# A change to a kernel

A Trainium2 kernel in Tile. Each change is traced through the code before it is run; then its result is given, and at the end why.

## The inputs

From the reference program:

~~~python
D_MODEL = 1024
BATCH = 1
SEQ = 256
DEPTH = 1
CHUNK = 64
Q_BLOCK = 128
EPS = 1e-6
ROPE_THETA = 10000.0
DA_HEADS = 4
DA_HEAD_DIM = 64
DA_V_DIM = 2 * DA_HEAD_DIM
DA_QK_WIDTH = DA_HEADS * 2 * DA_HEAD_DIM
DA_WIDTH = DA_HEADS * DA_V_DIM
HG_HEADS = 4
HG_KEY_DIM = 128
HG_V_DIM = 128
HG_WIDTH = HG_HEADS * HG_KEY_DIM
N_BRANCHES = 2
IN_SPLITS = [DA_QK_WIDTH, DA_QK_WIDTH, DA_WIDTH,
             HG_WIDTH, HG_WIDTH, HG_HEADS * HG_V_DIM, HG_HEADS * HG_V_DIM,
             D_MODEL, D_MODEL]
IN_COLS = sum(IN_SPLITS)
N_EXPERTS = 32
TOP_K = 4
D_EXPERT = D_MODEL
SWIGLU_LIMIT = 7.0
SWIGLU_ALPHA = 1.702
MOE_BLOCK = 256
kernel_name = "hybrid_diffattn_hgrn2_moe_block"
_drawn_inputs = setup_inputs
def setup_inputs(seed: int = 0) -> dict:
    key = jax.random.key(seed)
    ks = jax.random.split(key, 32)
    nrm = lambda k, shape, s: jax.random.normal(k, shape, jnp.float32) * s
    gain = lambda k, shape: 1.0 + 0.05 * jax.random.normal(k, shape, jnp.float32)
    L, D, E = DEPTH, D_MODEL, N_EXPERTS
    return {
        "x": nrm(ks[0], (BATCH, SEQ, D), 1.0),
        "c": nrm(ks[1], (BATCH, D), 1.0),
        "w_mod": nrm(ks[2], (L, D, 6 * D), 0.5 * D ** -0.5),
        "b_mod": nrm(ks[3], (L, 6 * D), 0.02),
        "norm_pre_mix": gain(ks[4], (L, D)),
        "norm_post_mix": gain(ks[5], (L, D)),
        "w_in": nrm(ks[6], (L, D, IN_COLS), D ** -0.5),
        "da_lambda_q1": nrm(ks[7], (L, DA_HEAD_DIM), 0.1),
        "da_lambda_k1": nrm(ks[8], (L, DA_HEAD_DIM), 0.1),
        "da_lambda_q2": nrm(ks[9], (L, DA_HEAD_DIM), 0.1),
        "da_lambda_k2": nrm(ks[10], (L, DA_HEAD_DIM), 0.1),
        "da_subln": gain(ks[11], (L, DA_V_DIM)),
        "hg_lb_logits": nrm(ks[12], (L + 1, HG_WIDTH), 0.1),
        "hg_norm": gain(ks[13], (L, HG_V_DIM)),
        "w_branch_a": nrm(ks[14], (L, DA_WIDTH, D), DA_WIDTH ** -0.5),
        "w_branch_b": nrm(ks[15], (L, HG_HEADS * HG_V_DIM, D), (HG_HEADS * HG_V_DIM) ** -0.5),
        "w_out": nrm(ks[16], (L, D, D), D ** -0.5),
        "norm_pre_ffn": gain(ks[17], (L, D)),
        "norm_post_ffn": gain(ks[18], (L, D)),
        "router_w": nrm(ks[19], (L, D, E), D ** -0.5),
        "router_b": nrm(ks[20], (L, E), 0.01),
        "w_gate_up": nrm(ks[21], (L, E, D, 2 * D_EXPERT), D ** -0.5),
        "b_gate_up": nrm(ks[22], (L, E, 2 * D_EXPERT), 0.02),
        "w_down": nrm(ks[23], (L, E, D_EXPERT, D), D_EXPERT ** -0.5),
        "b_down": nrm(ks[24], (L, E, D), 0.02),
    }
def setup_inputs(seed=0):
    import zlib
    import numpy as np
    out = dict(_drawn_inputs(seed))
    spreads = {}
    factors = {'da_lambda_q1': 2.699,
     'da_lambda_k1': 3.796,
     'da_lambda_q2': 8.0,
     'da_lambda_k2': 7.882,
     'hg_lb_logits': 5.893,
     'norm_post_ffn': 3.997,
     'router_b': 3.634,
     'b_gate_up': 8.0,
     'b_down': 8.0}
    for name, (base, spread) in spreads.items():
        noise = np.random.default_rng([zlib.crc32(name.encode()), seed]).standard_normal(out[name].shape)
        drawn = base * np.exp(spread * noise) if base else spread * noise
        out[name] = __import__('jax').numpy.asarray(drawn.astype(out[name].dtype))
    for name, factor in factors.items():
        out[name] = (out[name] * factor).astype(out[name].dtype)
    return out
~~~

## The kernel

This version passes the check below. Parts that the changes do not touch are left out, as marked.

~~~python
import math
from collections import deque
from contextlib import ExitStack, nullcontext
import numpy as np
import concourse.bass as bass
import concourse.tile as tile
from concourse import mybir
from concourse.masks import make_identity
from concourse._compat import with_exitstack
F32 = mybir.dt.float32
F32R = mybir.dt.float32r
BF16 = mybir.dt.bfloat16
I32 = mybir.dt.int32
AF = mybir.ActivationFunctionType
ALU = mybir.AluOpType
AX = mybir.AxisListType
ET = mybir.EngineType
PSUM = bass.MemoryType.PSUM
P = 128
D = 1024
S = 256
KD = D // P
NT = S // P
NE = 32
TOPK = 4
DFF = 1024
H = 4
EPS = 1e-6
LIMIT = 7.0
ALPHA = 1.702
LAMBDA_INIT = 0.8 - 0.6 * math.exp(0.0)
CH = 64
U = 32
CA = 96
KI = (4, 8)
EB = 2
GB = 4
BIG = 3.0e38
NA = 16
NM = 2
LASTS = 27
NEG = float(np.finfo(np.float32).min)
@with_exitstack
def kernel_body(ctx, tc, a, out):
    nc = tc.nc
    const = ctx.enter_context(tc.tile_pool(name="const", bufs=1, side="left"))
    arena = ctx.enter_context(tc.tile_pool(name="arena", bufs=1, side="left"))
    small = ctx.enter_context(tc.tile_pool(name="small", bufs=4, side="left"))
    lctx = ExitStack()
    late = lctx.enter_context(tc.tile_pool(name="late", bufs=1, side="right"))
    psa = ctx.enter_context(tc.tile_pool(name="psa", bufs=4, space=PSUM))
    psb = ctx.enter_context(tc.tile_pool(name="psb", bufs=2, space=PSUM))
    psc = ctx.enter_context(tc.tile_pool(name="psc", bufs=2, space=PSUM))
    def bank(pool, *shape):
        t = pool.tile([P, 512], F32, name="bank")
        if not shape:
            return t
        if len(shape) == 2:
            return t[:, : shape[0] * shape[1]].rearrange("p (a b) -> p a b", b=shape[1])
        return t[:, : shape[0]]
    piece = lambda i, dt=F32: (arena if i < NA else mo).tile([P, 2048], dt, name="piece", tag=f"ar{i}", bufs=1)
    held = {}
    def ar(i):
        if i not in held:
            held[i] = piece(i)
        return held[i]
    slots = deque()
    def use(*pieces):
        slots.clear()
        slots.extend(pieces)
    def chunk(src, *shape):
        v = part(spot(), 0, *shape)
        nc.sync.dma_start(v, src)
        return v
    def spot():
        slots.rotate(-1)
        return piece(slots[-1])
    def part(t, off, *shape):
        t = ar(t) if isinstance(t, int) else t
        v = t[:, off : off + int(np.prod(shape))]
        if len(shape) == 2:
            return v.rearrange("p (a b) -> p a b", b=shape[1])
        if len(shape) == 3:
            return v.rearrange("p (a b c) -> p a b c", b=shape[1], c=shape[2])
        return v
    ordered = {}
    def seq(engine, f):
        with tc.issue_after(ordered[engine].ins) if engine in ordered else nullcontext():
            ordered[engine] = f()
    V, A, T, G_ = "vector", "scalar", "tensor", "gpsimd"
    now = lambda engine, f: f()
    parts = deque((11, 12, 13))
    def split(v, n, m, order=False):
        hi = late.tile([P, 2048], F32R, name="hi", bufs=3).rearrange("p (a b) -> p a b", b=m)
        (seq if order else now)(A, lambda: nc.scalar.copy(hi, v))
        lo = piece(parts[0], F32R).rearrange("p (a b) -> p a b", b=m)
        parts.rotate(-1)
        (seq if order else now)(V, lambda: nc.vector.tensor_tensor(lo, v, hi.bitcast(F32), ALU.subtract))
        return hi, lo
    def split_between(v, m, before):
        hi = late.tile([P, 2048], F32R, name="hi", bufs=3).rearrange("p (a b) -> p a b", b=m)
        lo = piece(parts[0], F32R).rearrange("p (a b) -> p a b", b=m)
        parts.rotate(-1)
        for i in range(2):
            before(i)
            h = slice(2 * i, 2 * i + 2)
            seq(A, lambda: nc.scalar.copy(hi[:, h], v[:, h]))
            seq(V, lambda: nc.vector.tensor_tensor(lo[:, h], v[:, h], hi[:, h].bitcast(F32), ALU.subtract))
        return hi, lo
    def mm3(out, lhs, rhs, start, stop):
        (ah, al), (bh, bl) = lhs, rhs
        nc.tensor.matmul(out, ah, bh, start=start, stop=False, skip_group_check=True)
        nc.tensor.matmul(out, ah, bl, start=False, stop=False, skip_group_check=True)
        return nc.tensor.matmul(out, al, bh, start=False, stop=stop, skip_group_check=True)
    rows = lambda ap, r0, n: ap[r0 : r0 + n * P, :].rearrange("(k p) n -> p k n", p=P)
    as_rows = lambda ap: ap.rearrange("(r q) -> r q", q=P)
    one_row = lambda ap: ap.rearrange("(o q) -> o q", o=1)
    x = const.tile([P, NT, D], F32, name="x")
    nc.sync.dma_start(x, a["x"].rearrange("(t p) d -> p t d", p=P))
    crow = late.tile([KD, P], F32, name="crow")
    nc.sync.dma_start(crow, as_rows(a["c"]))
    vec = late.tile([P, P], F32, name="vec")
# ... lines 123 to 125 left out
    def mod_loads(h, between=()):
        ws, between = [], list(between)
        for i in range(KD // 2):
            w = part(piece(slots.popleft()), 0, 2, 2, 512)
            for m in range(2):
                nc.sync.dma_start(w[:, m], rows(a["w_mod"], 2 * P * i, 2)[:, :, 512 * (2 * m + h) : 512 * (2 * m + h + 1)])
                for r0, r1, n in between[:2]:
                    nc.sync.dma_start(vec[r0:r1], as_rows(a[n]))
                del between[:2]
            ws.append(w)
        return ws
    use(1, 4, 5, 6)
    mods = mod_loads(0, vec_rows)
    ident = const.tile([P, P], F32, name="ident")
    make_identity(nc, ident)
    mhalf = const.tile([P, 8], F32, name="mhalf")
    nc.gpsimd.memset(mhalf, -0.5)
    ones = late.tile([P, P], F32, name="ones")
    nc.gpsimd.memset(ones, 1.0)
    lower = late.tile([P, P], F32, name="lower")
    nc.gpsimd.affine_select(out=lower, in_=ones, pattern=[[1, P]], compare_op=ALU.is_gt, fill=0.0,
                            base=0, channel_multiplier=-1)
    iota = const.tile([P, S + CA], F32, name="iota")
    nc.gpsimd.iota(iota, pattern=[[1, S + CA]], base=1, channel_multiplier=0, allow_small_or_imprecise_dtypes=True)
    xn2 = const.tile([P, NT, D], F32, name="xn2")
    acc = const.tile([P, NT, D], F32, name="acc")
    gw2 = const.tile([P, KD], F32, name="gw2")
    s2 = late.tile([P, D], F32, name="s2")
    bgu = const.tile([96, 2 * DFF], BF16, name="bgu")
    sel = const.tile([96, NE], BF16, name="sel")
    cols = late.tile([P, P], F32, name="cols")
    modc = const.tile([P, 32], F32, name="modc")
    sa1 = late.tile([P, KD], F32, name="sa1")
    sa2 = const.tile([P, KD], F32, name="sa2")
    posm = const.tile([P, NT, NE], F32, name="posm")
    gates = const.tile([P, NT, NE], F32, name="gates")
    counts = const.tile([1, NE + 1], I32, name="counts")
# ... lines 163 to 167 left out
    def rot(n, *shape):
        t, off, size, bufs = {"t0": (4, 0, 512, 2), "t1": (4, 1024, 512, 2), "t2": (5, 0, 512, 2), "at": (5, 1024, 256, 2)}[n]
        turn[n] = (turn.get(n, -1) + 1) % bufs
        return part(t, off + size * turn[n], *shape)
    def rstd_of(ss, n, dim):
        v = small.tile([P, 8], F32, name="rs_v")[:, :n]
        r = small.tile([P, 8], F32, name="rs_r")[:, :n]
        nc.vector.tensor_scalar(v, ss, 1.0 / dim, EPS, ALU.mult, ALU.add)
        nc.gpsimd.tensor_tensor(r, v, mhalf[:, :n], ALU.pow)
        return r
    def square_mean(junk, v, ms):
        return nc.scalar.activation(junk, v, AF.Square, scale=D**-0.5, accum_out=ms)
    def rstd_of_halves(ms, order=False):
        v = small.tile([P, 1], F32, name="rh_v")
        r = small.tile([P, 1], F32, name="rh_r")
        (seq if order else now)(V, lambda: nc.vector.scalar_tensor_tensor(v, ms[:, 0:1], EPS, ms[:, 1:2], ALU.add, ALU.add))
        nc.gpsimd.tensor_tensor(r, v, mhalf[:, 0:1], ALU.pow)
        return r
    pt = bank(psb, KD)
    nc.tensor.transpose(pt, crow, ident[0:KD, 0:KD])
    csil = late.tile([P, KD], F32, name="csil")
    first = nc.scalar.activation(csil, pt, AF.Sigmoid)
    nc.vector.tensor_tensor(csil, pt, csil, ALU.mult)
    csx = late.tile([P, KD, 32], F32, name="csx")
    nc.vector.tensor_copy(csx, csil.unsqueeze(2).to_broadcast([P, KD, 32]))
    ssx = late.tile([P, NT], F32, name="ssx")
# ... lines 194 to 200 left out
    def mod_part(pm, i, w):
        for j in range(4):
            last = nc.tensor.matmul(pm[32 * j : 32 * j + 32], csx[:, 2 * i + j % 2], w[:, j // 2, j % 2], start=i == 0, stop=i == KD // 2 - 1)
        return last
    def mod_half(h, pm):
        m = late.tile([P, 512], F32, name="modrow")
        seq(A, lambda: nc.scalar.copy(m, pm))
        ptm = bank(psb, 4, P)
        for i in range(4):
            seq(T, lambda: nc.tensor.transpose(ptm[:, i], m[:, i * P : (i + 1) * P], ident))
        src = ptm.rearrange("p i (m k r) -> p k m i r", m=2, k=2)[..., 0]
        of_half = lambda v: v.rearrange("p (m k) -> p m k", m=2)[:, :, 4 * h : 4 * h + 4]
        seq(V, lambda: nc.vector.tensor_tensor(of_half(modc[:, 0:16]), src[:, 0], of_half(b_sh1_sc1), ALU.add))
        seq(V, lambda: nc.vector.tensor_tensor(of_half(modc[:, 0:16]), of_half(modc[:, 0:16]), src[:, 1], ALU.add))
        ks = slice(4 * h, 4 * h + 4)
        seq(V, lambda: nc.vector.scalar_tensor_tensor(sa1[:, ks], sc1[:, ks], 1.0, npm[:, ks], ALU.add, ALU.mult))
    def transposed_cols(src, kp, pool):
        ph = bank(pool, 2, S)
        for k in range(2):
            for t in range(NT):
                nc.tensor.transpose(ph[:, k, t * P : (t + 1) * P], src[:, t, (2 * kp + k) * P : (2 * kp + k + 1) * P], ident)
        return ph
    hTh, hTl = (part(piece(i, F32R), 0, KD, S) for i in (14, 15))
    def normed(kp, ph, engine):
        f = late.tile([P, 512], F32, name="f", bufs=2).rearrange("p (k s) -> p k s", k=2)
        for i in range(2):
            ki = slice(2 * kp + i, 2 * kp + i + 1)
            if engine is A:
                seq(A, lambda: nc.scalar.activation(f[:, i], ph[:, i], AF.Identity, bias=sh1[:, ki], scale=sa1[:, ki]))
            else:
                seq(V, lambda: nc.vector.tensor_scalar(f[:, i], ph[:, i], sa1[:, ki], sh1[:, ki], ALU.mult, ALU.add))
        return f
    def normed_split(kp, f):
        ks = slice(2 * kp, 2 * kp + 2)
        seq(A, lambda: nc.scalar.copy(hTh[:, ks], f))
        seq(V, lambda: nc.vector.tensor_tensor(hTl[:, ks], f, hTh[:, ks].bitcast(F32), ALU.subtract))
    def win_chunk(i, kh):
        return chunk(rows(a["w_in"], 512 * kh, 4)[:, :, 512 * i : 512 * (i + 1)], 4, 512)
    def win_half(i, kh, order=False):
        return split(win_chunk(i, kh), 4, 512, order)
    def win(i, order=False):
        return [win_half(i, kh, order) for kh in range(2)]
    def proj(w):
        pp = [bank(psa) for t in range(NT)]
        for kh, (wh, wl) in enumerate(w):
            for t in range(NT):
                ts = slice(t * P, (t + 1) * P)
                for k in range(4):
                    K = 4 * kh + k
                    mm3(pp[t], (hTh[:, K, ts], hTl[:, K, ts]), (wh[:, k], wl[:, k]), K == 0, K == KD - 1)
        return pp
    def proj_T(pp, kh, w, hs=range(H), ks=range(4)):
        wh, wl = w
        for h in hs:
            hs = slice(h * P, (h + 1) * P)
            for k in ks:
                K = 4 * kh + k
                last = mm3(pp[h // 2][:, h % 2], (wh[:, k, hs], wl[:, k, hs]), (hTh[:, K], hTl[:, K]), K == 0 and h % 2 == 0, K == KD - 1)
        return last
# ... lines 260 to 267 left out
    subs = late.tile([P, 1], F32, name="subs")
    seq(V, lambda: nc.vector.tensor_scalar(subs, cols[:, 88:89], 1.0 - LAMBDA_INIT, None, ALU.mult))
    lbm = late.tile([P, H], F32, name="lbm")
    seq(V, lambda: nc.vector.tensor_tensor(lbm, cols[:, 80:84], cols[:, 84:88], ALU.max))
    lbd = late.tile([P, 2, H], F32, name="lbd")
    seq(V, lambda: nc.vector.tensor_tensor(lbd[:, 0], cols[:, 80:84], lbm, ALU.subtract))
    seq(V, lambda: nc.vector.tensor_tensor(lbd[:, 1], cols[:, 84:88], lbm, ALU.subtract))
    lbe = late.tile([P, 2, H], F32, name="lbe")
    seq(A, lambda: nc.scalar.activation(lbe, lbd, AF.Exp))
    lb = late.tile([P, H], F32, name="lb")
    olb = late.tile([P, H], F32, name="olb")
# ... lines 279 to 311 left out
    lamv = late.tile([P, 4, 64], F32, name="lamv")
    for i, n in enumerate(("da_lambda_q1", "da_lambda_q2", "da_lambda_k1", "da_lambda_k2")):
        nc.sync.dma_start(lamv[:, i], one_row(a[n]).to_broadcast([P, 64]))
    rope = late.tile([P, 2, NT, 64], F32, name="rope")
    nc.sync.dma_start(rope[:, 0], a["rope_cos"].rearrange("(t p) d -> p t d", p=P))
    nc.sync.dma_start(rope[:, 1], a["rope_sin"].rearrange("(t p) d -> p t d", p=P))
    rw = late.tile([P, KD, NE], F32, name="rw")
    nc.sync.dma_start(rw, a["router_w"].rearrange("(k p) e -> p k e", p=P))
    rb = late.tile([P, NE], F32, name="rb")
# ... lines 321 to 323 left out
    selr = late.tile([96, NE], F32, name="selr")
# ... lines 325 to 329 left out
    def vec_sum(c0, rest):
        ga = home("s8", D)
        def step(kk):
            w = chunk(rows(a["w_mod"], kk * 2 * P, 2)[:, :, c0 : c0 + D], 2, D)
            for k in range(2):
                c = csil[:, 2 * kk + k : 2 * kk + k + 1]
                if kk + k:
                    nc.vector.scalar_tensor_tensor(ga, w[:, k], c, ga, ALU.mult, ALU.add)
                else:
                    nc.vector.tensor_scalar(ga, w[:, k], c, None, ALU.mult)
        def last():
            if rest is gate1:
                return gate1(ga)
            pc = bank(psb, KD)
            for k in range(KD):
                nc.tensor.matmul(pc[:, k : k + 1], ga[:, k * P : (k + 1) * P], ones[:, 0:1], start=True, stop=True)
            rest(pc)
        return [lambda kk=kk: step(kk) for kk in range(KD // 2)] + [last]
    def rows_of(v, pool):
        banks = [bank(pool) for n in range(2)]
        for k in range(KD):
            nc.tensor.matmul(banks[k // 4][:, k % 4 * P : (k % 4 + 1) * P], v[:, k : k + 1].to_broadcast([P, P]), ident, start=True, stop=True)
        return banks
    sh2, sc2 = modc[:, 16:24], modc[:, 24:32]
    gw1 = home("s4", D)
    def shift(pc):
        nc.vector.tensor_tensor(sh2, pc, b_sh2, ALU.add)
    def scale(pc):
        nc.vector.tensor_tensor(sc2, pc, b_sc2, ALU.add)
        nc.vector.scalar_tensor_tensor(sa2, sc2, 1.0, npf, ALU.add, ALU.mult)
    def gate2(pc):
        nc.vector.tensor_tensor(gw2, pc, b_g2, ALU.add)
        nc.vector.tensor_tensor(gw2, gw2, npost2, ALU.mult)
    brow = late.tile([P, 512], F32, name="modrow")
    def gate1(ga):
        for n in range(2):
            ns = slice(512 * n, 512 * (n + 1))
            nc.vector.tensor_tensor(ga[32 * n : 32 * n + 1, ns], ga[32 * n : 32 * n + 1, ns], brow[32 * n : 32 * n + 1], ALU.add)
            pg = bank(psb)
            nc.tensor.matmul(pg, ones, ga[:, ns], start=True, stop=True)
            nc.vector.tensor_tensor(gw1[:, ns], pg, gw1[:, ns], ALU.mult)
    def gate1_loads():
        nc.sync.dma_start(gw1, one_row(a["norm_post_mix"]).to_broadcast([P, D]))
        for n in range(2):
            nc.sync.dma_start(brow[32 * n : 32 * n + 1], one_row(a["b_mod"][2 * D + 512 * n : 2 * D + 512 * (n + 1)]))
    side = deque(vec_sum(3 * D, shift) + vec_sum(4 * D, scale) + vec_sum(5 * D, gate2) + vec_sum(2 * D, gate1))
    def aside(n):
        for _ in range(min(n, len(side))):
            side.popleft()()
    def roped(w, dst):
        pp = proj(w)
        for t in range(NT):
# ... lines 382 to 394 left out
    cm = late.tile([P, P], F32, name="cm")
# ... lines 396 to 421 left out
    lamp = late.tile([P, 2, 64], F32, name="lamp")
    nc.vector.tensor_tensor(lamp, lamv[:, 0:2], lamv[:, 2:4], ALU.mult)
    lams = late.tile([P, 4], F32, name="lams")
    nc.vector.tensor_reduce(lams[:, 0:2], lamp, AX.X, ALU.add)
    lame = late.tile([P, 4], F32, name="lame")
    nc.scalar.activation(lame[:, 0:2], lams[:, 0:2], AF.Exp)
    nlam = late.tile([P, 1], F32, name="nlam")
# ... lines 429 to 450 left out
    for t, pp in enumerate(proj(w)):
# ... lines 452 to 458 left out
    AT = home("s0", NT, H, P)
# ... lines 460 to 481 left out
    for t, pp in enumerate(proj(win(2))):
# ... lines 483 to 485 left out
    for b in range(NT):
        nk = (b + 1) * P
        pb = part(2, 0, H, 2 * nk).rearrange("p h (m s) -> p h m s", m=2) if b else home("s6", H, 2 * nk).rearrange("p h (m s) -> p h m s", m=2)
        sm = late.tile([P, H, 2], F32, name=f"sm{b}")
        for hp in range(2):
# ... lines 491 to 495 left out
            for m, ps in enumerate(both):
                nc.vector.memset(ps[0:CH, :, nk - CH : nk], NEG)
                nm = small.tile([P, 2], F32, name="nm")
# ... lines 499 to 503 left out
        ri = late.tile([P, H, 2], F32, name=f"ri{b}")
        nc.vector.reciprocal(ri, sm)
        cf = late.tile([P, H], F32, name=f"cf{b}")
# ... lines 507 to 513 left out
    def head_rstd(src):
        sq5 = rot("t1", 512)
        ss = small.tile([P, H], F32, name="ssb")
        nc.scalar.activation(sq5, src.rearrange("p h v -> p (h v)"), AF.Square)
        nc.vector.tensor_reduce(ss, sq5.rearrange("p (h v) -> p h v", h=H), AX.X, ALU.add)
        return rstd_of(ss, H, P)
# ... lines 520 to 538 left out
    siga, sigb = xn2, acc
    def gate(i, dst, n):
        for t, pp in enumerate(proj(win(i))):
            nc.scalar.activation(dst[:, t, 512 * n : 512 * (n + 1)], pp, AF.Sigmoid)
# ... lines 543 to 561 left out
    def transposed_y(src, i, scale):
        dst = piece(i, F32R)
        dh, dl = part(dst, 0, H, S), part(dst, 1024, H, S)
        for t in range(NT):
# ... lines 566 to 569 left out
            f = late.tile([P, 512], F32, name="f", bufs=2).rearrange("p (h s) -> p h s", h=H)
# ... lines 571 to 605 left out
    for kp in range(KD // 2):
        ph = transposed_cols(mg, kp, psa)
        ks = slice(2 * kp, 2 * kp + 2)
        nc.scalar.copy(mTh[:, ks], ph)
        nc.vector.tensor_tensor(mTl[:, ks], ph, mTh[:, ks].bitcast(F32), ALU.subtract)
    py = [[bank(psa) for n in range(2)] for t in range(NT)]
    junk = lambda: late.tile([P, 512], BF16, name="junk", bufs=2)
    my = late.tile([P, NT, 2], F32, name="my")
    mx = late.tile([P, NT, 2], F32, name="mx")
    def w_out_half(n):
        ns = slice(512 * n, 512 * (n + 1))
        wo = [split(chunk(rows(a["w_out"], 512 * kh, 4)[:, :, ns], 4, 512), 4, 512) for kh in range(2)]
        def times(t, ks):
            ts = slice(t * P, (t + 1) * P)
            for K in ks:
                wh, wl = wo[K // 4]
                last = mm3(py[t][n], (mTh[:, K, ts], mTl[:, K, ts]), (wh[:, K % 4], wl[:, K % 4]), K == 0, K == KD - 1)
            return last
        return times
    def square(t, n):
        return square_mean(junk(), py[t][n], my[:, t, n : n + 1])
    def gated(t, n):
        return nc.vector.tensor_tensor(py[t][n], py[t][n], gw1[:, 512 * n : 512 * (n + 1)], ALU.mult)
    rwm = late.tile([P, KD, NE], F32, name="rwm")
    lg, top = const.tile([P, NT, NE], F32, name="lg"), const.tile([P, NT, 8], F32, name="top")
    mask = const.tile([P, NT, NE], F32, name="mask")
    hT2 = [acc[:, t].rearrange("p (k s) -> p k s", k=KD) for t in range(NT)]
    def router_weights():
        nc.vector.tensor_tensor(rwm, rw, sa2.unsqueeze(2).to_broadcast([P, KD, NE]), ALU.mult)
        pl = bank(psb, NE)
        for k in range(KD):
            nc.tensor.matmul(pl, sh2[:, k : k + 1].to_broadcast([P, P]), rw[:, k], start=k == 0, stop=k == KD - 1)
        nc.vector.tensor_tensor(rb, pl, rb, ALU.add)
    def residual(t, n, r):
        ns = slice(512 * n, 512 * (n + 1))
        seq(V, lambda: nc.vector.scalar_tensor_tensor(x[:, t, ns], py[t][n], r, x[:, t, ns], ALU.mult, ALU.add))
        seq(A, lambda: square_mean(junk(), x[:, t, ns], mx[:, t, n : n + 1]))
    def rstd(ms):
        r = small.tile([P, 1], F32, name="rh_r")
        v = small.tile([P, 1], F32, name="rh_v")
        seq(V, lambda: nc.vector.scalar_tensor_tensor(v, ms[:, 0:1], EPS, ms[:, 1:2], ALU.add, ALU.add))
        nc.gpsimd.tensor_tensor(r, v, mhalf[:, 0:1], ALU.pow)
        return r
    def transposed_x(t, n):
        ph = bank(psc, 4, P)
        for k in range(4):
            seq(T, lambda: nc.tensor.transpose(ph[:, k], x[:, t, (4 * n + k) * P : (4 * n + k + 1) * P], ident))
        return ph
    def logits(t, between=lambda k: None):
        pl = bank(psb, NE)
        for k in range(KD):
            between(k)
            seq(T, lambda: nc.tensor.matmul(pl, hT2[t][:, k], rwm[:, k], start=k == 0, stop=k == KD - 1))
        return pl
    def largest(t, pl, r2):
        seq(V, lambda: nc.vector.scalar_tensor_tensor(lg[:, t], pl, r2, rb, ALU.mult, ALU.add))
        seq(V, lambda: nc.vector.max(top[:, t], lg[:, t]))
        seq(V, lambda: nc.vector.memset(top[:, t, TOPK:8], BIG))
        rep = late.tile([P, NE], F32, name="rep", bufs=2)
        seq(V, lambda: nc.vector.match_replace(rep, top[:, t], lg[:, t], -BIG))
        seq(V, lambda: nc.vector.tensor_tensor(mask[:, t], rep, lg[:, t], ALU.not_equal))
    def slots_of(t):
        pr = bank(psb, NE)
        if t:
            nc.tensor.matmul(pr, ones, mask[:, 0], start=True, stop=False)
        seq(T, lambda: nc.tensor.matmul(pr, lower, mask[:, t], start=t == 0, stop=True))
        return pr
# ... lines 673 to 713 left out
    def count():
        seq(V, lambda: nc.vector.tensor_copy(counts[:, 0:NE], prc[0:1]))
        seq(V, lambda: nc.vector.tensor_reduce(counts[:, NE : NE + 1], prc[0:1], AX.X, ALU.max))
    def softmax():
        for t in range(NT):
            nv = small.tile([P, 1], F32, name="nv")
            nc.vector.tensor_scalar(nv, top[:, t, 0:1], -1.0, None, ALU.mult)
            ex = small.tile([P, NE], F32, name="ex", bufs=2)
            nc.scalar.activation(ex, lg[:, t], AF.Exp, bias=nv)
            nc.vector.tensor_tensor(ex, ex, mask[:, t], ALU.mult)
            gs = small.tile([P, 1], F32, name="gs")
            nc.vector.tensor_reduce(gs, ex, AX.X, ALU.add)
            nc.vector.reciprocal(gs, gs)
            nc.vector.tensor_scalar(gates[:, t], ex, gs, None, ALU.mult)
    for i, t in enumerate((14, 15, 11, 12, 13, 7)):
        slots.insert(2 + i, t)
    lctx.close()
    mo = ctx.enter_context(tc.tile_pool(name="mo", bufs=2, side="right", reuse_waits="tile"))
    for i in range(NM):
        slots.insert(8 + i, NA + i)
    nc.gpsimd.memset(acc, 0.0)
    def down_bias():
        p = spot()[0:NE]
        bdn, gT = part(p, 0, D), part(p, D, S)
        nc.sync.dma_start(bdn, a["b_down"])
        def turn():
            pg = bank(psc, S)
            for t in range(NT):
                last = nc.tensor.transpose(pg[0:NE, t * P : (t + 1) * P], gates[:, t], ident)
            nc.scalar.copy(gT, pg[0:NE])
            return last
        def add(t, n):
            ns = slice(512 * n, 512 * (n + 1))
            pc = bank(psc)
            last = nc.tensor.matmul(pc, gT[:, t * P : (t + 1) * P], bdn[:, ns], start=True, stop=True)
            nc.vector.tensor_tensor(acc[:, t, ns], acc[:, t, ns], pc, ALU.add)
            return last
        return [turn] + [lambda t=t, n=n: add(t, n) for t in range(NT) for n in range(2)]
    def slot_is(oh, t, e0, ne, s0, n):
        return nc.vector.tensor_tensor(oh, iota[:, None, s0 : s0 + n].to_broadcast([P, ne, n]),
                                       posm[:, t, e0 : e0 + ne].unsqueeze(2).to_broadcast([P, ne, n]), ALU.is_equal)
    def onehot(e0, ne, s0, n):
        oh = mo.tile([P, NT, EB, CA], F32, name="oh")
        oh = oh.rearrange("p t e c -> p t (e c)")[:, :, : ne * n].rearrange("p t (e c) -> p t e c", c=n)
        for t in range(NT):
            slot_is(oh[:, t], t, e0, ne, s0, n)
        return oh.rearrange("p t e c -> p t (e c)")
    def gathered(ph, xg, kp, cs):
        k = 2 * kp
        nc.scalar.activation(xg[:, k, cs], ph[:, 0], AF.Identity, bias=sh2[:, k : k + 1], scale=sa2[:, k : k + 1])
        nc.vector.tensor_scalar(xg[:, k + 1, cs], ph[:, 1], sa2[:, k + 1 : k + 2], sh2[:, k + 1 : k + 2], ALU.mult, ALU.add)
    def gather(oh, xg, kp, c0=0, c1=None, pool=psc):
        cs = slice(c0, c1 or oh.shape[2])
        ph = bank(pool, 2, cs.stop - c0)
        for j in range(2):
            k = 2 * kp + j
            for t in range(NT):
                last = nc.tensor.matmul(ph[:, j], xn2[:, t, k * P : (k + 1) * P], oh[:, t, cs], start=t == 0, stop=t == NT - 1)
        gathered(ph, xg, kp, cs)
        return last
    def gather_batch(e0):
        xg = mo.tile([P, KD, EB * CA], F32, name="xg")
        oh = onehot(e0, EB, 0, CA)
        return xg, [lambda kp=kp: gather(oh, xg, kp) for kp in range(KD // 2)]
    def swiglu(g, u, s):
        nc.vector.tensor_scalar(g, g, LIMIT, None, ALU.min)
        nc.scalar.activation(s, g, AF.Sigmoid, scale=ALPHA)
        nc.vector.tensor_scalar(u, u, LIMIT, -LIMIT, ALU.min, ALU.max)
        nc.vector.tensor_tensor(s, g, s, ALU.mult)
        nc.vector.scalar_tensor_tensor(s, u, 1.0, s, ALU.add, ALU.mult)
        return s
    quarter = lambda v, q: v.rearrange("p (h q c) -> p h q c", h=2, q=4)[:, :, q]
    halves = lambda v: v.rearrange("p (h c) -> p h c", h=2)
    def gate_up(e, xg, wg, cnt):
        pp = [bank(psa) for _ in range(CA // U)]
        def bias(u):
            for q in range(4):
                nc.tensor.matmul(halves(pp[u][U * q : U * q + U]), sel[:, e : e + 1].to_broadcast([96, U]), quarter(bgu, q),
                                 start=True, stop=False, skip_group_check=True)
        def some(u, ks):
            for k in ks:
                for q in range(4):
                    last = nc.tensor.matmul(halves(pp[u][U * q : U * q + U]), xg[:, k, U * u : U * u + U], quarter(wg[k][:, 0], q),
                                            start=False, stop=k == KD - 1, skip_group_check=True)
            return last
        bias(0)
        ki = KI[e > 0]
        for kp in range(KD // ki):
            ks = range(ki * kp, ki * kp + ki)
            last = some(0, ks)
            with tc.If(cnt > U):
                if kp == 0:
                    bias(1)
                some(1, ks)
                with tc.If(cnt > 2 * U):
                    if kp == 0:
                        bias(2)
                    some(2, ks)
        return pp
    def transposed(act, at, n, pt=None):
        pt = bank(psb, n, P) if pt is None else pt[:, : n * P].rearrange("p (a b) -> p a b", b=P)
        for j in range(n):
            last = nc.tensor.transpose(pt[:, j], act[:, j * P : (j + 1) * P], ident)
        nc.scalar.copy(at, pt)
        return last
    def down(at, wd):
        py = bank(psb)
        for kk in range(KD):
            q, j = divmod(kk, 2)
            for c in range(4):
                nc.tensor.matmul(py[U * c : U * c + U, 0:256], at[:, j, U * q : U * q + U], wd[kk // 2][:, kk % 2, 256 * c : 256 * (c + 1)],
                                 start=kk == 0, stop=kk == KD - 1, skip_group_check=True)
        return py
    def placed(py, y, r):
        for c in range(4):
            dst, src = y[U * r : U * r + U, 256 * c : 256 * (c + 1)], py[U * c : U * c + U, 0:256]
            nc.vector.tensor_copy(dst, src) if c % 2 else nc.scalar.copy(dst, src)
    def weigh(gd, i, t, s0):
        nc.vector.tensor_scalar(gd, iota[:, None, s0 : s0 + gd.shape[2]].to_broadcast(list(gd.shape)), posm[:, t, i : i + 1], gates[:, t, i : i + 1],
                                ALU.is_equal, ALU.mult)
    def weighted_group(e, gt):
        gd = mo.tile([P, NT, GB, U], F32, name="gd", bufs=1)
        for t in range(NT):
            slot_is(gd[:, t], t, e, GB, 0, U)
            nc.vector.tensor_tensor(gd[:, t], gd[:, t], gates[:, t, e : e + GB].unsqueeze(2).to_broadcast([P, GB, U]), ALU.mult)
        def turn():
            pt = bank(psc, NT, P)
            for t in range(NT):
                last = nc.tensor.transpose(pt[:, t], gd[:, t].rearrange("p z c -> p (z c)"), ident)
            nc.scalar.copy(gt, pt.rearrange("p t s -> p (t s)"))
            return last
        return turn
    def combine_group(gt, y):
        def part(t, n):
            ns = slice(512 * n, 512 * (n + 1))
            pc = bank(psc)
            last = nc.tensor.matmul(pc, gt[:, t * P : (t + 1) * P], y[:, ns], start=True, stop=True)
            nc.vector.tensor_tensor(acc[:, t, ns], acc[:, t, ns], pc, ALU.add)
            return last
        return [lambda t=t, n=n: part(t, n) for t in range(NT) for n in range(2)]
    def more_sum(gto, py):
        yo = mo.tile([P, 256], F32, name="yo", tag="gdo", bufs=1)
        nc.scalar.copy(yo, py[:, 0:256])
        for c in range(4):
            pc = bank((psc, psb)[c % 2], NT, 256)
            for t in range(NT):
                nc.tensor.matmul(pc[:, t], gto[32 * c : 32 * c + 32, t * P : (t + 1) * P], yo[32 * c : 32 * c + 32], start=True, stop=True)
            cs = slice(256 * c, 256 * (c + 1))
            nc.vector.tensor_tensor(acc[:, :, cs], acc[:, :, cs], pc, ALU.add)
    def more_sum_into(fin, gto, py):
        yo = mo.tile([P, KD, EB * CA], F32, name="xg").rearrange("p k c -> p (k c)")[:, :D]
        nc.vector.memset(yo, 0.0)
        for c in range(4):
            nc.scalar.copy(yo[32 * c : 32 * c + 32, 256 * c : 256 * (c + 1)], py[32 * c : 32 * c + 32, 0:256])
        for t in range(NT):
            for n in range(2):
                nc.tensor.matmul(fin[t][n], gto[:, t * P : (t + 1) * P], yo[:, 512 * n : 512 * (n + 1)], start=False, stop=True,
                                 skip_group_check=True)
    def more(e, u, so, wd, fin=None, pt=None):
        ato, gto = mo.tile([P, 2, P], F32, name="ato", bufs=1), mo.tile([P, S], F32, name="gto", bufs=1)
        transposed(so, ato, 2)
        gdo = mo.tile([P, NT, 4, U], F32, name="gdo", bufs=1)
        pt = bank(psc, S) if pt is None else pt[:, :S]
        for t in range(NT):
            weigh(gdo[:, t], e, t, U * u)
            nc.tensor.transpose(pt[:, t * P : (t + 1) * P], gdo[:, t].rearrange("p z c -> p (z c)"), ident)
        nc.scalar.copy(gto, pt)
        py = down(ato, wd)
        more_sum(gto, py) if fin is None else more_sum_into(fin, gto, py)
    def rest_of(e, s0, fin, pp):
        xr = mo.tile([P, KD, EB * CA], F32, name="xg")
        oh = onehot(e, 1, s0, P)
        for kp in range(KD // 2):
            gather(oh, xr, kp, pool=psb)
        wg = [chunk(rows(a["w_gate_up"][e], P * k, 1), 1, 2 * DFF) for k in range(KD)]
        wd = [chunk(rows(a["w_down"][e], 2 * P * i, 2), 2, D) for i in range(4)]
        p = spot()
        at, gt, s = part(p, 0, 2, 4, P), part(p, 2 * 4 * P, S), part(p, 2 * 4 * P + S, 512)
        for h in range(2):
            for i in range(2):
                ns = slice(1024 * i + 512 * h, 1024 * i + 512 * h + 512)
                nc.tensor.matmul(pp[i], sel[:, e : e + 1].to_broadcast([96, P]), bgu[:, ns], start=True, stop=False)
                for k in range(KD):
                    nc.tensor.matmul(pp[i], xr[:, k, :P], wg[k][:, 0, ns], start=False, stop=k == KD - 1)
            transposed(swiglu(*pp, s), at[:, h], 4)
        gd = mo.tile([P, NT, GB, U], F32, name="gd", bufs=1)
        pt = bank(psb, S)
        for t in range(NT):
            gv = gd[:, t].rearrange("p z c -> p (z c)")
            weigh(gv.unsqueeze(1), e, t, s0)
            nc.tensor.transpose(pt[:, t * P : (t + 1) * P], gv, ident)
        nc.scalar.copy(gt, pt)
        for n in range(2):
            ns = slice(512 * n, 512 * (n + 1))
            py = bank(psb)
            for kk in range(KD):
                nc.tensor.matmul(py, at[:, kk // 4, kk % 4], wd[kk // 2][:, kk % 2, ns], start=kk == 0, stop=kk == KD - 1)
            nc.scalar.copy(s, py)
            for t in range(NT):
                nc.tensor.matmul(fin[t][n], gt[:, t * P : (t + 1) * P], s, start=False, stop=True, skip_group_check=True)
    def rare(fin, spare):
        for _ in range(4):
            slots.pop()
        engines = [ET.PE, ET.Activation, ET.DVE, ET.SP]
        with tc.If(nc.values_load(counts[0:1, NE : NE + 1], engines=engines, min_val=0, max_val=S) > CA):
            for e in range(NE):
                cnt = nc.values_load(counts[0:1, e : e + 1], engines=engines, min_val=0, max_val=S)
                with tc.If(cnt > CA):
                    rest_of(e, CA, fin, spare)
                    with tc.If(cnt > CA + P):
                        rest_of(e, CA + P, fin, spare)
    xg = mo.tile([P, KD, EB * CA], F32, name="xg")
    oh = mo.tile([P, NT, EB, CA], F32, name="oh")
# ... lines 927 to 931 left out
    for t in range(NT):
        for k in range(KD):
            seq(T, lambda: nc.tensor.matmul(ph[k // 2][:, k % 2], xn2[:, t, k * P : (k + 1) * P], oh[:, t, 0:CA], start=t == k % 2 == 0,
                                            stop=t == NT - 1, skip_group_check=True))
    for kp in range(KD // 2):
        gathered(ph[kp], xg, kp, slice(0, CA))
    first = [lambda kp=kp: gather(oh, xg, kp, CA) for kp in range(KD // 2)]
    softmax()
    pend = None
    for e in range(NE):
        r = e % GB
        cnt = nc.values_load(counts[0:1, e : e + 1], engines=[ET.PE, ET.Activation, ET.DVE], min_val=0, max_val=S)
        wg = [chunk(rows(a["w_gate_up"][e], P * k, 1), 1, 2 * DFF) for k in range(KD)]
        if e == LASTS:
            w2 = part(piece(slots.popleft()), 0, 2, 512)
            for n, pr in enumerate(rows_of(gw2, psc)):
                nc.scalar.copy(w2[:, n], pr)
        pp = gate_up(e, xg[:, :, e % EB * CA : (e % EB + 1) * CA], wg, cnt)
        act = swiglu(pp[0][:, 0:256], pp[0][:, 256:512], mo.tile([P, 256], F32, name="s", bufs=1))
        fill = []
        if r == 0:
            fill = combine_group(*pend) if pend is not None else []
            gt = mo.tile([P, S], F32, name="gt", bufs=1)
            fill.insert(2, weighted_group(e, gt))
            y = mo.tile([P, D], F32, name="y", bufs=1)
        if e == 0:
            fill += first
        if e % EB == 0:
            xgn, todo = gather_batch(e + EB) if e + EB < NE else (None, [])
            fill += todo[:1]
        elif e < NE - 1:
            fill += todo[1:] + (down_bias() if e == LASTS else [])
        else:
            fin = [[bank(psc), bank(psc)], [bank(psa), bank(psa)]]
            def before(t, n):
                return nc.tensor.matmul(fin[t][n], ident, acc[:, t, 512 * n : 512 * (n + 1)], start=True, stop=False, skip_group_check=True)
            fill = [lambda t=t, n=n: before(t, n) for t in range(NT) for n in range(2)]
        at = mo.tile([P, 2, P], F32, name="actT", bufs=1)
        so = mo.tile([P, 2, 256], F32, name="so", bufs=1)
        wd = [chunk(rows(a["w_down"][e], 2 * P * i, 2), 2, D) for i in range(4)]
        for g in fill:
            g()
        transposed(act, at, 2)
        with tc.If(cnt > U):
            swiglu(pp[1][:, 0:256], pp[1][:, 256:512], so[:, 0])
            with tc.If(cnt > 2 * U):
                swiglu(pp[2][:, 0:256], pp[2][:, 256:512], so[:, 1])
        if e == NE - 1:
            spare = [bank(psa), bank(psa)]
            rare(fin, spare)
        placed(down(at, wd), y, r)
        with tc.If(cnt > U):
            ends = (fin, spare[0]) if e == NE - 1 else ()
            more(e, 1, so[:, 0], wd, *ends)
            with tc.If(cnt > 2 * U):
                more(e, 2, so[:, 1], wd, *ends)
        if e % EB == EB - 1:
            xg = xgn
        if r == GB - 1:
            pend = (gt, y)
    for t in range(NT):
        for n in range(2):
            nc.tensor.matmul(fin[t][n], gt[:, t * P : (t + 1) * P], y[:, 512 * n : 512 * (n + 1)], start=False, stop=True, skip_group_check=True)
    def mean(t):
        sq = mo.tile([P, 512], BF16, name="fsq", tag="oh")
        ss = small.tile([P, 2], F32, name="fss")
        for n in range(2):
            square_mean(sq, fin[t][n], ss[:, n : n + 1])
            seq(V, lambda: nc.vector.tensor_tensor(acc[:, t, 512 * n : 512 * (n + 1)], fin[t][n], w2[:, n], ALU.mult))
            yield
        yield rstd_of_halves(ss, True)
    def finish(t, n, r):
        ns = slice(512 * n, 512 * (n + 1))
        seq(V, lambda: nc.vector.scalar_tensor_tensor(x[:, t, ns], acc[:, t, ns], r, x[:, t, ns], ALU.mult, ALU.add))
        nc.sync.dma_start(out[t * P : (t + 1) * P, ns], x[:, t, ns])
# ... lines 1007 to 1016 left out
def _rope_tables():
    pos = np.arange(S, dtype=np.float32)
    inv = np.float32(10000.0) ** (-np.arange(0, 64, 2, dtype=np.float32) / np.float32(64))
    ang = (pos[:, None] * inv[None, :].astype(np.float32)).astype(np.float32)
    cos, sin = np.cos(ang).astype(np.float32), np.sin(ang).astype(np.float32)
    return np.concatenate([cos, cos], axis=1), np.concatenate([-sin, sin], axis=1)
_SHAPES = {
# ... lines 1024 to 1029 left out
def kernel(**inputs):
# ... lines 1031 to 1037 left out
    for n, v in host.items():
        arrays[f"in_{n}_dram"] = v
        args[n] = nc.dram_tensor(f"in_{n}_dram", v.shape, mybir.dt.from_np(v.dtype), kind="ExternalInput").ap()
    out = nc.dram_tensor("out_0_dram", (S, D), F32, kind="ExternalOutput").ap()
# ... lines 1042 to 1046 left out
~~~

## The check

Each version is built for the chip and then run in the instruction-level simulator with its race detector on. The run must end, and the outputs must be finite and agree with the reference within bounds. A version can fail by a data race, a semaphore race, a deadlock, NaN or inf, wrong values, a read of memory that it has not written, or a refusal by the build. The simulator fills memory that was never written with NaN and refuses most reads of bytes that still belong to an earlier tile. Tile gives a tile its slot at its first write; tiles of one tag take their slots in the order in which the code first writes them, while other ready work may be reordered; a deadlock over slots is found when the kernel is built.

## Change 1, to the kernel above

~~~diff
--- before.py
+++ after.py
@@ -32,9 +32,7 @@
 CH = 64
 U = 32
 CA = 96
-KI = (4, 8)
 EB = 2
-GB = 4
 BIG = 3.0e38
 NA = 16
 NM = 2
@@ -48,9 +46,9 @@
     small = ctx.enter_context(tc.tile_pool(name="small", bufs=4, side="left"))
     lctx = ExitStack()
     late = lctx.enter_context(tc.tile_pool(name="late", bufs=1, side="right"))
-    psa = ctx.enter_context(tc.tile_pool(name="psa", bufs=4, space=PSUM))
     psb = ctx.enter_context(tc.tile_pool(name="psb", bufs=2, space=PSUM))
     psc = ctx.enter_context(tc.tile_pool(name="psc", bufs=2, space=PSUM))
+    psa = lctx.enter_context(tc.tile_pool(name="psa", bufs=4, space=PSUM))
     def bank(pool, *shape):
         t = pool.tile([P, 512], F32, name="bank")
         if not shape:
@@ -729,6 +727,8 @@
         slots.insert(2 + i, t)
     lctx.close()
     mo = ctx.enter_context(tc.tile_pool(name="mo", bufs=2, side="right", reuse_waits="tile"))
+    psd = ctx.enter_context(tc.tile_pool(name="psd", bufs=2, space=PSUM, reuse_waits="tile"))
+    pse = ctx.enter_context(tc.tile_pool(name="pse", bufs=2, space=PSUM, reuse_waits="tile"))
     for i in range(NM):
         slots.insert(8 + i, NA + i)
     nc.gpsimd.memset(acc, 0.0)
@@ -785,7 +785,7 @@
     quarter = lambda v, q: v.rearrange("p (h q c) -> p h q c", h=2, q=4)[:, :, q]
     halves = lambda v: v.rearrange("p (h c) -> p h c", h=2)
     def gate_up(e, xg, wg, cnt):
-        pp = [bank(psa) for _ in range(CA // U)]
+        pp = [bank(psd), bank(psd), bank(pse)]
         def bias(u):
             for q in range(4):
                 nc.tensor.matmul(halves(pp[u][U * q : U * q + U]), sel[:, e : e + 1].to_broadcast([96, U]), quarter(bgu, q),
@@ -793,20 +793,16 @@
         def some(u, ks):
             for k in ks:
                 for q in range(4):
-                    last = nc.tensor.matmul(halves(pp[u][U * q : U * q + U]), xg[:, k, U * u : U * u + U], quarter(wg[k][:, 0], q),
-                                            start=False, stop=k == KD - 1, skip_group_check=True)
-            return last
+                    nc.tensor.matmul(halves(pp[u][U * q : U * q + U]), xg[:, k, U * u : U * u + U], quarter(wg[k][:, 0], q),
+                                     start=False, stop=k == KD - 1, skip_group_check=True)
         bias(0)
-        ki = KI[e > 0]
-        for kp in range(KD // ki):
-            ks = range(ki * kp, ki * kp + ki)
-            last = some(0, ks)
+        bias(1)
+        for ks in (range(4), range(4, KD)):
+            some(0, ks)
             with tc.If(cnt > U):
-                if kp == 0:
-                    bias(1)
                 some(1, ks)
                 with tc.If(cnt > 2 * U):
-                    if kp == 0:
+                    if ks[0] == 0:
                         bias(2)
                     some(2, ks)
         return pp
@@ -816,26 +812,24 @@
             last = nc.tensor.transpose(pt[:, j], act[:, j * P : (j + 1) * P], ident)
         nc.scalar.copy(at, pt)
         return last
-    def down(at, wd):
-        py = bank(psb)
-        for kk in range(KD):
+    def down(at, wd, py, kks, start):
+        for kk in kks:
             q, j = divmod(kk, 2)
             for c in range(4):
-                nc.tensor.matmul(py[U * c : U * c + U, 0:256], at[:, j, U * q : U * q + U], wd[kk // 2][:, kk % 2, 256 * c : 256 * (c + 1)],
-                                 start=kk == 0, stop=kk == KD - 1, skip_group_check=True)
-        return py
+                nc.tensor.matmul(py[U * c : U * c + U], at[:, j, U * q : U * q + U], wd[kk // 2][:, kk % 2, 256 * c : 256 * (c + 1)],
+                                 start=start and kk == 0, stop=kk == KD - 1, skip_group_check=True)
     def placed(py, y, r):
         for c in range(4):
-            dst, src = y[U * r : U * r + U, 256 * c : 256 * (c + 1)], py[U * c : U * c + U, 0:256]
+            dst, src = y[U * r : U * r + U, 256 * c : 256 * (c + 1)], py[U * c : U * c + U]
             nc.vector.tensor_copy(dst, src) if c % 2 else nc.scalar.copy(dst, src)
     def weigh(gd, i, t, s0):
         nc.vector.tensor_scalar(gd, iota[:, None, s0 : s0 + gd.shape[2]].to_broadcast(list(gd.shape)), posm[:, t, i : i + 1], gates[:, t, i : i + 1],
                                 ALU.is_equal, ALU.mult)
-    def weighted_group(e, gt):
-        gd = mo.tile([P, NT, GB, U], F32, name="gd", bufs=1)
+    def weighted_pair(e, gt):
+        gd = mo.tile([P, NT, EB, 2 * U], F32, name="gd", bufs=1)
         for t in range(NT):
-            slot_is(gd[:, t], t, e, GB, 0, U)
-            nc.vector.tensor_tensor(gd[:, t], gd[:, t], gates[:, t, e : e + GB].unsqueeze(2).to_broadcast([P, GB, U]), ALU.mult)
+            slot_is(gd[:, t], t, e, EB, 0, 2 * U)
+            nc.vector.tensor_tensor(gd[:, t], gd[:, t], gates[:, t, e : e + EB].unsqueeze(2).to_broadcast([P, EB, 2 * U]), ALU.mult)
         def turn():
             pt = bank(psc, NT, P)
             for t in range(NT):
@@ -843,7 +837,7 @@
             nc.scalar.copy(gt, pt.rearrange("p t s -> p (t s)"))
             return last
         return turn
-    def combine_group(gt, y):
+    def combine_pair(gt, y):
         def part(t, n):
             ns = slice(512 * n, 512 * (n + 1))
             pc = bank(psc)
@@ -853,7 +847,7 @@
         return [lambda t=t, n=n: part(t, n) for t in range(NT) for n in range(2)]
     def more_sum(gto, py):
         yo = mo.tile([P, 256], F32, name="yo", tag="gdo", bufs=1)
-        nc.scalar.copy(yo, py[:, 0:256])
+        nc.scalar.copy(yo, py)
         for c in range(4):
             pc = bank((psc, psb)[c % 2], NT, 256)
             for t in range(NT):
@@ -864,7 +858,7 @@
         yo = mo.tile([P, KD, EB * CA], F32, name="xg").rearrange("p k c -> p (k c)")[:, :D]
         nc.vector.memset(yo, 0.0)
         for c in range(4):
-            nc.scalar.copy(yo[32 * c : 32 * c + 32, 256 * c : 256 * (c + 1)], py[32 * c : 32 * c + 32, 0:256])
+            nc.scalar.copy(yo[32 * c : 32 * c + 32, 256 * c : 256 * (c + 1)], py[32 * c : 32 * c + 32])
         for t in range(NT):
             for n in range(2):
                 nc.tensor.matmul(fin[t][n], gto[:, t * P : (t + 1) * P], yo[:, 512 * n : 512 * (n + 1)], start=False, stop=True,
@@ -878,7 +872,8 @@
             weigh(gdo[:, t], e, t, U * u)
             nc.tensor.transpose(pt[:, t * P : (t + 1) * P], gdo[:, t].rearrange("p z c -> p (z c)"), ident)
         nc.scalar.copy(gto, pt)
-        py = down(ato, wd)
+        py = bank(psb, 2, 256)[:, 0]
+        down(ato, wd, py, range(KD), True)
         more_sum(gto, py) if fin is None else more_sum_into(fin, gto, py)
     def rest_of(e, s0, fin, pp):
         xr = mo.tile([P, KD, EB * CA], F32, name="xg")
@@ -896,7 +891,7 @@
                 for k in range(KD):
                     nc.tensor.matmul(pp[i], xr[:, k, :P], wg[k][:, 0, ns], start=False, stop=k == KD - 1)
             transposed(swiglu(*pp, s), at[:, h], 4)
-        gd = mo.tile([P, NT, GB, U], F32, name="gd", bufs=1)
+        gd = mo.tile([P, NT, EB, 2 * U], F32, name="gd", bufs=1)
         pt = bank(psb, S)
         for t in range(NT):
             gv = gd[:, t].rearrange("p z c -> p (z c)")
@@ -939,56 +934,55 @@
     softmax()
     pend = None
     for e in range(NE):
-        r = e % GB
+        j = e % EB
         cnt = nc.values_load(counts[0:1, e : e + 1], engines=[ET.PE, ET.Activation, ET.DVE], min_val=0, max_val=S)
         wg = [chunk(rows(a["w_gate_up"][e], P * k, 1), 1, 2 * DFF) for k in range(KD)]
         if e == LASTS:
             w2 = part(piece(slots.popleft()), 0, 2, 512)
             for n, pr in enumerate(rows_of(gw2, psc)):
                 nc.scalar.copy(w2[:, n], pr)
-        pp = gate_up(e, xg[:, :, e % EB * CA : (e % EB + 1) * CA], wg, cnt)
-        act = swiglu(pp[0][:, 0:256], pp[0][:, 256:512], mo.tile([P, 256], F32, name="s", bufs=1))
+        pp = gate_up(e, xg[:, :, j * CA : (j + 1) * CA], wg, cnt)
+        act = mo.tile([P, 2, 256], F32, name="s", bufs=1)
+        for u in range(2):
+            swiglu(pp[u][:, 0:256], pp[u][:, 256:512], act[:, u])
+        wd = [chunk(rows(a["w_down"][e], 2 * P * i, 2), 2, D) for i in range(4)]
         fill = []
-        if r == 0:
-            fill = combine_group(*pend) if pend is not None else []
+        if j == 0:
+            fill = combine_pair(*pend) if pend is not None else []
             gt = mo.tile([P, S], F32, name="gt", bufs=1)
-            fill.insert(2, weighted_group(e, gt))
+            fill.insert(2, weighted_pair(e, gt))
             y = mo.tile([P, D], F32, name="y", bufs=1)
-        if e == 0:
-            fill += first
-        if e % EB == 0:
+            if e == 0:
+                fill += first
             xgn, todo = gather_batch(e + EB) if e + EB < NE else (None, [])
             fill += todo[:1]
         elif e < NE - 1:
-            fill += todo[1:] + (down_bias() if e == LASTS else [])
+            fill = todo[1:] + (down_bias() if e == LASTS else [])
         else:
-            fin = [[bank(psc), bank(psc)], [bank(psa), bank(psa)]]
+            fin = [[bank(psc), bank(psc)], [bank(psd), bank(psd)]]
             def before(t, n):
                 return nc.tensor.matmul(fin[t][n], ident, acc[:, t, 512 * n : 512 * (n + 1)], start=True, stop=False, skip_group_check=True)
             fill = [lambda t=t, n=n: before(t, n) for t in range(NT) for n in range(2)]
-        at = mo.tile([P, 2, P], F32, name="actT", bufs=1)
-        so = mo.tile([P, 2, 256], F32, name="so", bufs=1)
-        wd = [chunk(rows(a["w_down"][e], 2 * P * i, 2), 2, D) for i in range(4)]
         for g in fill:
             g()
-        transposed(act, at, 2)
+        at = [mo.tile([P, 2, P], F32, name=f"at{u}", bufs=1) for u in range(2)]
+        for u in range(2):
+            transposed(act[:, u], at[u], 2)
+        py = bank(psb, 2, 256)
+        down(at[0], wd, py[:, 0], range(KD), True)
+        down(at[1], wd, py[:, 1], range(1), False)
         with tc.If(cnt > U):
-            swiglu(pp[1][:, 0:256], pp[1][:, 256:512], so[:, 0])
-            with tc.If(cnt > 2 * U):
-                swiglu(pp[2][:, 0:256], pp[2][:, 256:512], so[:, 1])
-        if e == NE - 1:
-            spare = [bank(psa), bank(psa)]
-            rare(fin, spare)
-        placed(down(at, wd), y, r)
-        with tc.If(cnt > U):
-            ends = (fin, spare[0]) if e == NE - 1 else ()
-            more(e, 1, so[:, 0], wd, *ends)
-            with tc.If(cnt > 2 * U):
-                more(e, 2, so[:, 1], wd, *ends)
-        if e % EB == EB - 1:
-            xg = xgn
-        if r == GB - 1:
-            pend = (gt, y)
+            down(at[1], wd, py[:, 1], range(1, KD), False)
+        for u in range(2):
+            placed(py[:, u], y, 2 * j + u)
+        ends = (fin, bank(pse)) if e == NE - 1 else ()
+        with tc.If(cnt > 2 * U):
+            so = mo.tile([P, 256], F32, name="so", bufs=1)
+            more(e, 2, swiglu(pp[2][:, 0:256], pp[2][:, 256:512], so), wd, *ends)
+        if j == EB - 1:
+            xg, pend = xgn, (gt, y)
+    rare(fin, [bank(pse), bank(pse)])
+    gt, y = pend
     for t in range(NT):
         for n in range(2):
             nc.tensor.matmul(fin[t][n], gt[:, t * P : (t + 1) * P], y[:, 512 * n : 512 * (n + 1)], start=False, stop=True, skip_group_check=True)
~~~

### Trace

1. Hunks in order.
- `KI` and `GB` go.
- `psa` (4 banks) moves into `lctx`, above `psb` and `psc`. After `lctx.close()`, `psd` and `pse` open with 2 banks each.
- `gate_up` takes `[bank(psd), bank(psd), bank(pse)]`, `bias(1)` is unconditional, and k runs in two groups of four.
- `down` takes `py`, a kk range and `start`. `placed`, `more` and `more_sum*` use 256-wide views.
- Groups of 4×32 slots become pairs of 2×64 (`weighted_pair`, `combine_pair`).
- The loop runs `swiglu` and `placed` for units 0 and 1 always, unit 2 under `cnt > 2 * U`. Tags `s` and `so` are resized, `at0` and `at1` replace `actT`, and `wd` loads come before the fill.
- `rare` moves behind the loop.

2. PSUM totals. Early: psb 2 + psc 2 + psa 4 = 8. Late: 2 + 2 + 2 + 2 = 8. The ExitStack closes `psa` first, and it is the topmost PSUM pool, so stack order holds. Does printed code use `psa` after the close? `rows_of(gw2, psc)`, `gather(... pool=psc)`, `fin` and the spares name psc, psd or pse; no printed use remains. The allocation of `ph` is in left-out lines 927 to 931 and is not guessed at.

3. `gate_up`, e=0. `bias(0)` writes four quadrants of one bank with start=True, each over 512 columns; `bias(1)` does the same in the second psd bank. `some(0, range(4))` and `some(0, range(4, 8))` add k=0..7. Inside the inner `If`, `ks[0] == 0` is true for the first group only, so `bias(2)` runs once, before k=0. Both groups test the same `cnt`. The middle and last experts run identically.

4. If `cnt <= U`, what does `swiglu(pp[1]...)` read? `bias(1)` has written all 128 partitions and 512 columns, so the read meets finite bias. The group has had no stop, but the Trainium skill's PSUM page says last_mm has no observable effect on hardware, and that hardware allows a synchronised read in mid-group; `bias` and `some` also pass `skip_group_check=True` throughout. `swiglu` has at most one PSUM input per VectorE instruction: `tensor_tensor(s, g, s)` with g in PSUM, then `scalar_tensor_tensor(s, u, 1.0, s)` with u in PSUM. Legal.

5. Two accumulations share one psb bank: `py[:, 0]` is columns 0..255, `py[:, 1]` is 256..511. Could a start in one erase the other? `down(at[0], ..., range(KD), True)` starts at kk=0 in each of four quadrants, which clears the bits of the whole 2 KiB bank there. Then `down(at[1], ..., range(1), False)` finds clear bits in columns 256..511 and overwrites, and kk=1..7 add. No start follows in this bank. By the skill's PSUM page this is the idiom of first_mm on the first matmul only, with disjoint columns. The order among these matmuls rests on the tensor queue, whose MATMULs complete in program order; could the scheduler put kk=0 of at[1] before at[0]'s start? The writes have disjoint columns, so an address-only dependency would not bind them. However, `transposed(act[:, 0])` precedes, both chains use the same `wd`, and the chains are traced in this order with at[0] ready first. Some exposure remains: at[1] is available only after a later ACT copy, whereas at[0]'s kk=0 matmuls are ready before it and rank earlier. The bank-level tracking of same-tensor accesses also keeps queue order. This closes on the bank-level tracking, though it is the riskiest point.

6. With `cnt <= U`, `py[:, 1]` holds only the kk=0 product, finite. `placed(py[:, 1], y, 2 * j + 1)` stores it at rows 64j+32..64j+63. `weighted_pair` builds z=EB, c=64, so row 64j+c is slot c+1 of expert e+j; slots 33..64 have no matching `posm` and weigh zero. Finite times zero is zero. With `cnt > U`, kk=1..7 complete it. Quadrants 2j+u are 0,1 then 2,3, so all 128 rows of y are written before the combine.

7. `placed`: ScalarE reads quadrants 0 and 2, VectorE 1 and 3, for both halves. The two engines never share a quadrant of this bank.

8. `gt` has bufs=1, yet the fill order at e=2 is part, part, `turn`, part, part. Does the new gt's write block itself? The ACT copy into the new gt waits for the last old read, while parts 2 and 3 on TensorE need no result of that copy. psc: pt holds one bank and the other serves the parts in turn. So the copy can be issued after them. y is first written in `placed`, after the whole fill. No cycle.

9. psd and pse rings. Each e takes both psd banks, and their last reads are the two unconditional swiglus before the fill. At e=31 `fin[1]` takes both psd banks, first written in `before`, after those reads. pse: pp[2] of 31 and the `ends` bank occupy two slots; the two spares are first written in `rare`, after the If that reads pp[2] and `ends`. `fin[0]` holds both psc banks; after it, `more` uses `pt` from pse and `rest_of` uses psb only. psb: pt, pt, py, then py is freed by `placed` before `more`. No wait reaches a later instruction.

10. `more(e, 2, ...)`: `weigh` starts at iota index 64, values 65..96, and unit 2 is `xg` columns 64..95. Slots 1..64 are in the pair, 65..96 here, and above 96 in `rare`. No slot is counted twice or dropped. For e<31 `more_sum` adds to acc before e=31 copies acc to fin; pair (28, 29) is combined in e=30's fill. Pair (30, 31) is combined after the loop through `gt, y = pend`.

11. `rare` behind the loop. Its `slots.pop()` four times still removes the four `wd` pieces of e=31, as those are the last four rotated; at e=27 the spot of `down_bias` now follows `wd`, leaving the count alike. `w2` was popped at the left. `fin` bits are already set by `before`, so additions accumulate whichever side of `more` they fall on.

12. Space in bytes. mo: pieces 16384, oh 3072, xg 12288, gd 1024, gdo 1024, ato 1024, gto 1024, s 2048, gt 1024, y 4096, at0+at1 2048, so 1024 = 46080, which is 1024 more than before (s +1024, at +1024, so −1024). Arena is 131072, printed const about 32100, small about 1400. The sum is about 210,650 against about 212,800. About 2,100 bytes remain, less any unseen const tile.

13. `e == 0`: `first` fills xg columns 96..191 for expert 1 before e=1 reads them. xg has two slots; `xgn` for 4/5 at e=2 takes the slot of 0/1, last read by e=1. `so` is written by swiglu inside the If that reads it. `at0` and `at1` are fully copied before `down`.

14. No fault follows from the printed lines. The riskiest new access is the start-less write to `py[:, 1]`, closed by the preceding `down(at[0], wd, py[:, 0], range(KD), True)`. The remaining doubt is the unseen `ph` allocation, the narrow space margin and the matmul order of step 5. The forecast is that the version passes.

Verdict before the run: it passes the check (chance of passing: 81 in 100).

### Result

The version passed the check. It also gave the right result on a Trainium2 chip.

## Why change 1 passed

A near version deadlocked:

~~~text
DeadlockException: Deadlock detected!
Tile bank_12957 (needed by I-12961, InstMatmult from kernel.py::964) is waiting for a slot of tag 'bank' (without tag= or offset=, a tile's tag is its name) of pool 'pse' (bufs=2); all of that tag's slots are held by bank_12822, bank_12956.
If the tiles on a line above must be live at the same time, raise bufs= for their tag or give some of them another tag.
  line 1039, in kernel: with _tile.TileContext(nc) as tc:
~~~

From that version to this one:

~~~diff
--- before.py
+++ after.py
@@ -960,5 +960,5 @@
             fill = todo[1:] + (down_bias() if e == LASTS else [])
         else:
-            fin = [[bank(psc), bank(psc)], [bank(pse), bank(pse)]]
+            fin = [[bank(psc), bank(psc)], [bank(psd), bank(psd)]]
             def before(t, n):
                 return nc.tensor.matmul(fin[t][n], ident, acc[:, t, 512 * n : 512 * (n + 1)], start=True, stop=False, skip_group_check=True)
@@ -976,9 +976,5 @@
         for u in range(2):
             placed(py[:, u], y, 2 * j + u)
-        ends = ()
-        if e == NE - 1:
-            spare = [bank(psd), bank(psd)]
-            rare(fin, spare)
-            ends = fin, spare[0]
+        ends = (fin, bank(pse)) if e == NE - 1 else ()
         with tc.If(cnt > 2 * U):
             so = mo.tile([P, 256], F32, name="so", bufs=1)
@@ -986,4 +982,5 @@
         if j == EB - 1:
             xg, pend = xgn, (gt, y)
+    rare(fin, [bank(pse), bank(pse)])
     gt, y = pend
     for t in range(NT):
~~~

The tight place is expert 31, where `fin` takes four PSUM banks that live to the end of the kernel. `gate_up` takes `[bank(psd), bank(psd), bank(pse)]`. `pp[2]` is read only in the later `with tc.If(cnt > 2 * U)`, through `swiglu(pp[2]...)`.

The near version put `fin[1]` in `pse`, which has two slots. The message's matmul is the one in `before`. Likely bank_12822 is `pp[2]`, bank_12956 is `fin[1][0]` and bank_12957 is `fin[1][1]`. `fin[1][1]` cannot start until `pp[2]` is released. The `If` that reads `pp[2]` also calls `more` with `fin`, whose `more_sum_into` adds to banks that `before` must write first. An `If` is scheduled as one unit, so this is a cycle.

Here `fin = [[bank(psc), bank(psc)], [bank(psd), bank(psd)]]` takes the banks of `pp[0]` and `pp[1]`. Their last readers are the unconditional `swiglu(pp[u]...)` calls, traced before the fill. `pse` then holds `pp[2]` and the `ends` bank. The `rare` spares follow both, because `rare(fin, [bank(pse), bank(pse)])` stands behind the loop.

The deciding rule comes from the message and the code: a tile waits while all slots of its tag are held, so at least one of those releases must not depend on that tile.

The trace in hindsight. The forecast was right, and step 9 decided it: it names the last readers of psd, the two holders of pse and the order of the spares. It did not spell out the cycle that psd avoids, and step 14 ranked step 5 as riskier.

Step 9 is false in "`rest_of` uses psb only": it allocates from psb, but also writes `pp[i]`, the two pse spares. The conclusion stands.

Step 5 leans on queue order, which the bank-level tracking of same-tensor accesses keeps, and on a guess about rank. The run settles this build's schedule. The sum in step 12 recounts to 46080 for mo and about 210,650 in all; the build settles the unseen remainder. Step 2 left `ph` open as left out, and the pass settles it. Whether a count above 64 or 96 occurred is not shown.

To carry over. When long-lived accumulators move into a small PSUM pool, list every tile that still holds a slot at their first write. Check that none is released only by a later conditional block that also uses those accumulators.
